# Final residual update of the second token half shared among VectorE, TensorE and ScalarE

A Trainium2 kernel in raw Bass, reviewed for correctness before it was run.

## The reference

~~~python
import math
import jax, jax.numpy as jnp
from jax import lax
import numpy as np
D_MODEL = 1024
BATCH = 1
SEQ = 512
DEPTH = 1
DEC_BATCH = 8
DEC_SEQ = 4
PAST_LEN = 4096
PAGE_SIZE = 128
D_MIX = D_MODEL
D_MLSTM = D_MIX // 2
MH = 4
DH = D_MLSTM // MH
D_S5 = D_MIX // 4
S5_CH = 16
S5_G = D_S5 // S5_CH
S5_P = 64
D_CONV = D_MIX - D_MLSTM - D_S5
CONV_W = 3
D_FF = ((8 * D_MODEL // 3 + 127) // 128) * 128
CHUNK = 64
EPS = 1e-6
SPLIT_SIZES = (D_MLSTM, D_MLSTM, D_MLSTM, D_MLSTM, MH, MH, D_S5, D_CONV, D_CONV, D_CONV)
PROJ_W = sum(SPLIT_SIZES)
kernel_name = "hymba_style_mlstm_s5_shortconv_macaron"
def _rms(x):
    xf = x.astype(jnp.float32)
    return xf * lax.rsqrt(jnp.mean(xf * xf, axis=-1, keepdims=True) + EPS)
def rmsnorm(x, g):
    return (_rms(x) * g.astype(jnp.float32)).astype(x.dtype)
def swiglu(x, w1, w3, w2):
    return (jax.nn.silu(x @ w1) * (x @ w3)) @ w2
def mlstm_chunkwise(q, k, v, ig, fg, C0, n0, m0):
    f32 = jnp.float32
    Bb, S, H, Dh = q.shape
    L = CHUNK if S % CHUNK == 0 else S
    NC = S // L
    q = q.astype(f32)
    k = k.astype(f32) * (Dh ** -0.5)
    v = v.astype(f32)
    it_all = ig.astype(f32)
    lf_all = jax.nn.log_sigmoid(fg.astype(f32))
    def to_chunks(a):
        return a.reshape((Bb, NC, L) + a.shape[2:]).swapaxes(0, 1)
    mask = jnp.tril(jnp.ones((L, L), dtype=bool))
    def step(carry, inp):
        C, n, m = carry
        qc, kc, vc, ic, lfc = inp
        bt = jnp.cumsum(lfc, axis=1).transpose(0, 2, 1)
        it = ic.transpose(0, 2, 1)
        dmat = bt[..., :, None] - bt[..., None, :] + it[..., None, :]
        dmat = jnp.where(mask, dmat, -jnp.inf)
        inter = bt + m[..., None]
        mt = jnp.maximum(jnp.max(dmat, axis=-1), inter)
        w = jnp.exp(dmat - mt[..., None])
        s_inter = jnp.exp(inter - mt)
        sqk = jnp.einsum('bthd,bshd->bhts', qc, kc) * w
        num = (jnp.einsum('bhts,bshd->bthd', sqk, vc)
               + s_inter.transpose(0, 2, 1)[..., None] * jnp.einsum('bhvk,bthk->bthv', C, qc))
        den = jnp.sum(sqk, axis=-1) + s_inter * jnp.einsum('bhk,bthk->bht', n, qc)
        h = num / jnp.maximum(jnp.abs(den), jnp.exp(-mt)).transpose(0, 2, 1)[..., None]
        m_new = mt[..., -1]
        wk = jnp.exp(bt[..., -1:] - bt + it - m_new[..., None])
        decay = jnp.exp(bt[..., -1] + m - m_new)
        C_new = decay[..., None, None] * C + jnp.einsum('bhs,bshv,bshk->bhvk', wk, vc, kc)
        n_new = decay[..., None] * n + jnp.einsum('bhs,bshk->bhk', wk, kc)
        return (C_new, n_new, m_new), h
    carry, hs = lax.scan(step, (C0.astype(f32), n0.astype(f32), m0.astype(f32)),
                         (to_chunks(q), to_chunks(k), to_chunks(v), to_chunks(it_all), to_chunks(lf_all)))
    h = hs.swapaxes(0, 1).reshape(Bb, S, H, Dh)
    return h, carry
def s5_ssm(u, a_re, a_im, log_dt, b_re, b_im, c_re, c_im, d_skip, h0_re, h0_im):
    f32 = jnp.float32
    Bb, S, _ = u.shape
    uf = u.astype(f32).reshape(Bb, S, S5_G, S5_CH)
    dt = jnp.exp(log_dt.astype(f32))[:, None]
    lre = jnp.minimum(a_re.astype(f32), -1e-4)
    lim = a_im.astype(f32)
    mag = jnp.exp(lre * dt)
    ab_re = mag * jnp.cos(lim * dt)
    ab_im = mag * jnp.sin(lim * dt)
    den = lre * lre + lim * lim
    nr = ab_re - 1.0
    fre = (nr * lre + ab_im * lim) / den
    fim = (ab_im * lre - nr * lim) / den
    bu_re = jnp.einsum('bsgc,gpc->bsgp', uf, b_re.astype(f32))
    bu_im = jnp.einsum('bsgc,gpc->bsgp', uf, b_im.astype(f32))
    x_re = fre * bu_re - fim * bu_im
    x_im = fre * bu_im + fim * bu_re
    A_re = jnp.broadcast_to(ab_re, x_re.shape)
    A_im = jnp.broadcast_to(ab_im, x_re.shape)
    def combine(e1, e2):
        a1r, a1i, b1r, b1i = e1
        a2r, a2i, b2r, b2i = e2
        return (a2r * a1r - a2i * a1i, a2r * a1i + a2i * a1r,
                a2r * b1r - a2i * b1i + b2r, a2r * b1i + a2i * b1r + b2i)
    Pr, Pi, Hr, Hi = lax.associative_scan(combine, (A_re, A_im, x_re, x_im), axis=1)
    h0r = h0_re.astype(f32)[:, None]
    h0i = h0_im.astype(f32)[:, None]
    hr = Hr + Pr * h0r - Pi * h0i
    hi = Hi + Pr * h0i + Pi * h0r
    y = jnp.einsum('bsgp,gcp->bsgc', hr, c_re.astype(f32)) - jnp.einsum('bsgp,gcp->bsgc', hi, c_im.astype(f32))
    y = y.reshape(Bb, S, D_S5) + d_skip.astype(f32) * u.astype(f32)
    return y.astype(u.dtype), hr[:, -1], hi[:, -1]
def short_conv(z, w, buf):
    S = z.shape[1]
    zp = jnp.concatenate([buf.astype(z.dtype), z], axis=1)
    y = w[0] * zp[:, 0:S]
    for j in range(1, CONV_W):
        y = y + w[j] * zp[:, j:j + S]
    return y, zp[:, -(CONV_W - 1):]
def mixer(h, w_in, ig_bias, fg_bias, s5_a_re, s5_a_im, s5_log_dt, s5_b_re, s5_b_im, s5_c_re, s5_c_im,
          s5_d, w_glu, conv_w, mix_g, w_out, C0, n0, m0, sr0, si0, cb0):
    Bb, S, _ = h.shape
    proj = h @ w_in
    idx = [int(i) for i in np.cumsum(SPLIT_SIZES)[:-1]]
    q, k, v, o, ig, fg, u, bg, cg, hc = jnp.split(proj, idx, axis=-1)
    hm, (C1, n1, m1) = mlstm_chunkwise(q.reshape(Bb, S, MH, DH), k.reshape(Bb, S, MH, DH),
                                        v.reshape(Bb, S, MH, DH), ig + ig_bias, fg + fg_bias, C0, n0, m0)
    hm = jax.nn.sigmoid(o.astype(jnp.float32)).reshape(Bb, S, MH, DH) * hm
    out_a = _rms(hm).reshape(Bb, S, D_MLSTM)
    ys, sr1, si1 = s5_ssm(u, s5_a_re, s5_a_im, s5_log_dt, s5_b_re, s5_b_im, s5_c_re, s5_c_im, s5_d, sr0, si0)
    g = jax.nn.gelu(ys)
    out_b = _rms(g * jax.nn.sigmoid(g @ w_glu))
    yc, cb1 = short_conv(cg * hc, conv_w, cb0)
    out_c = _rms(bg * yc)
    cat = (jnp.concatenate([out_a, out_b, out_c], axis=-1) * mix_g.astype(jnp.float32)).astype(h.dtype)
    return cat @ w_out, (C1, n1, m1, sr1, si1, cb1)
def block(x, ffn1_w1, ffn1_w3, ffn1_w2, ffn2_w1, ffn2_w3, ffn2_w2, norm_g, w_in, ig_bias, fg_bias,
          s5_a_re, s5_a_im, s5_log_dt, s5_b_re, s5_b_im, s5_c_re, s5_c_im, s5_d, w_glu, conv_w, mix_g, w_out,
          C0, n0, m0, sr0, si0, cb0):
    x = x + 0.5 * rmsnorm(swiglu(rmsnorm(x, norm_g[0]), ffn1_w1, ffn1_w3, ffn1_w2), norm_g[1])
    mo, st = mixer(rmsnorm(x, norm_g[2]), w_in, ig_bias, fg_bias, s5_a_re, s5_a_im, s5_log_dt, s5_b_re, s5_b_im,
                   s5_c_re, s5_c_im, s5_d, w_glu, conv_w, mix_g, w_out, C0, n0, m0, sr0, si0, cb0)
    x = x + rmsnorm(mo, norm_g[3])
    x = x + 0.5 * rmsnorm(swiglu(rmsnorm(x, norm_g[4]), ffn2_w1, ffn2_w3, ffn2_w2), norm_g[5])
    return x, st
def run_trunk(x, C0, n0, m0, sr0, si0, cb0, weights):
    new = ([], [], [], [], [], [])
    for l in range(DEPTH):
        lw = [w[l] for w in weights]
        x, st = block(x, *lw, C0[l], n0[l], m0[l], sr0[l], si0[l], cb0[l])
        for lst, s in zip(new, st):
            lst.append(s)
    return x, [jnp.stack(s) for s in new]
def setup_inputs(seed: int = 0) -> dict:
    key = jax.random.key(seed)
    ks = jax.random.split(key, 32)
    f32 = jnp.float32
    nrm = lambda k, shp, s: jax.random.normal(k, shp, f32) * s
    L = DEPTH
    a_im = jnp.broadcast_to(jnp.pi * jnp.arange(S5_P, dtype=f32), (L, S5_G, S5_P))
    fg_base = jnp.broadcast_to(jnp.linspace(3.0, 6.0, MH, dtype=f32), (L, MH))
    return {
        "x_prompt": nrm(ks[0], (BATCH, SEQ, D_MODEL), 1.0),
        "x_sample": nrm(ks[1], (DEC_BATCH, DEC_SEQ, D_MODEL), 1.0),
        "state_mlstm_C": nrm(ks[2], (L, DEC_BATCH, MH, DH, DH), 0.1),
        "state_mlstm_n": nrm(ks[3], (L, DEC_BATCH, MH, DH), 0.1),
        "state_mlstm_m": nrm(ks[4], (L, DEC_BATCH, MH), 0.5),
        "state_s5_re": nrm(ks[5], (L, DEC_BATCH, S5_G, S5_P), 0.5),
        "state_s5_im": nrm(ks[6], (L, DEC_BATCH, S5_G, S5_P), 0.5),
        "state_conv": nrm(ks[7], (L, DEC_BATCH, CONV_W - 1, D_CONV), 1.0),
        "ffn1_w1": nrm(ks[8], (L, D_MODEL, D_FF), D_MODEL ** -0.5),
        "ffn1_w3": nrm(ks[9], (L, D_MODEL, D_FF), D_MODEL ** -0.5),
        "ffn1_w2": nrm(ks[10], (L, D_FF, D_MODEL), D_FF ** -0.5),
        "ffn2_w1": nrm(ks[11], (L, D_MODEL, D_FF), D_MODEL ** -0.5),
        "ffn2_w3": nrm(ks[12], (L, D_MODEL, D_FF), D_MODEL ** -0.5),
        "ffn2_w2": nrm(ks[13], (L, D_FF, D_MODEL), D_FF ** -0.5),
        "norm_g": 1.0 + nrm(ks[14], (L, 6, D_MODEL), 0.02),
        "w_in": nrm(ks[15], (L, D_MODEL, PROJ_W), D_MODEL ** -0.5),
        "ig_bias": nrm(ks[16], (L, MH), 0.1),
        "fg_bias": fg_base + nrm(ks[17], (L, MH), 0.1),
        "s5_a_re": -0.5 + nrm(ks[18], (L, S5_G, S5_P), 0.01),
        "s5_a_im": a_im + nrm(ks[19], (L, S5_G, S5_P), 0.01),
        "s5_log_dt": jax.random.uniform(ks[20], (L, S5_G), f32, math.log(0.001), math.log(0.1)),
        "s5_b_re": nrm(ks[21], (L, S5_G, S5_P, S5_CH), (2 * S5_CH) ** -0.5),
        "s5_b_im": nrm(ks[22], (L, S5_G, S5_P, S5_CH), (2 * S5_CH) ** -0.5),
        "s5_c_re": nrm(ks[23], (L, S5_G, S5_CH, S5_P), (2 * S5_P) ** -0.5),
        "s5_c_im": nrm(ks[24], (L, S5_G, S5_CH, S5_P), (2 * S5_P) ** -0.5),
        "s5_d": nrm(ks[25], (L, D_S5), 1.0),
        "w_glu": nrm(ks[26], (L, D_S5, D_S5), D_S5 ** -0.5),
        "conv_w": nrm(ks[27], (L, CONV_W, D_CONV), CONV_W ** -0.5),
        "mix_g": 1.0 + nrm(ks[28], (L, D_MIX), 0.02),
        "w_out": nrm(ks[29], (L, D_MIX, D_MODEL), D_MIX ** -0.5),
    }
def reference(x_prompt, x_sample, state_mlstm_C, state_mlstm_n, state_mlstm_m, state_s5_re, state_s5_im,
              state_conv, ffn1_w1, ffn1_w3, ffn1_w2, ffn2_w1, ffn2_w3, ffn2_w2, norm_g, w_in, ig_bias, fg_bias,
              s5_a_re, s5_a_im, s5_log_dt, s5_b_re, s5_b_im, s5_c_re, s5_c_im, s5_d, w_glu, conv_w, mix_g, w_out):
    weights = (ffn1_w1, ffn1_w3, ffn1_w2, ffn2_w1, ffn2_w3, ffn2_w2, norm_g, w_in, ig_bias, fg_bias,
               s5_a_re, s5_a_im, s5_log_dt, s5_b_re, s5_b_im, s5_c_re, s5_c_im, s5_d, w_glu, conv_w, mix_g, w_out)
    f32 = jnp.float32
    bp = x_prompt.shape[0]
    zC = jnp.zeros((DEPTH, bp, MH, DH, DH), f32)
    zn = jnp.zeros((DEPTH, bp, MH, DH), f32)
    zm = jnp.zeros((DEPTH, bp, MH), f32)
    zs = jnp.zeros((DEPTH, bp, S5_G, S5_P), f32)
    zc = jnp.zeros((DEPTH, bp, CONV_W - 1, D_CONV), x_prompt.dtype)
    y_prompt, p_st = run_trunk(x_prompt, zC, zn, zm, zs, zs, zc, weights)
    y_sample, s_st = run_trunk(x_sample, state_mlstm_C, state_mlstm_n, state_mlstm_m,
                               state_s5_re, state_s5_im, state_conv, weights)
    return (y_prompt, y_sample, p_st[0], p_st[1], p_st[2], p_st[3], p_st[4], p_st[5],
            s_st[0], s_st[1], s_st[2], s_st[3], s_st[4], s_st[5])
_drawn_inputs = setup_inputs
def setup_inputs(seed=0):
    import zlib
    import numpy as np
    out = dict(_drawn_inputs(seed))
    spreads = {}
    factors = {}
    for name, (base, spread) in spreads.items():
        noise = np.random.default_rng([zlib.crc32(name.encode()), seed]).standard_normal(out[name].shape)
        drawn = base * np.exp(spread * noise) if base else spread * noise
        out[name] = __import__('jax').numpy.asarray(drawn.astype(out[name].dtype))
    for name, factor in factors.items():
        out[name] = (out[name] * factor).astype(out[name].dtype)
    return out
~~~

## The kernel before

This version passed the check below.

Parts that the change does not touch are left out, as marked.

~~~python
from contextlib import ExitStack
import numpy as np
import concourse.bass as bass
from concourse import mybir
F32 = mybir.dt.float32
F32R = mybir.dt.float32r
I32 = mybir.dt.int32
ALU = mybir.AluOpType
ACT = mybir.ActivationFunctionType
P = 128
D_MODEL, SEQ, DEC_BATCH, DEC_SEQ = 1024, 512, 8, 4
MH, DH, S5_G, S5_P, S5_CH, D_CONV, CONV_W = 4, 128, 16, 64, 16, 256, 3
D_FF = 2816
EPS = 1e-6
TS = DEC_BATCH * DEC_SEQ
T = SEQ + TS
HALF = T // 2
KD = D_MODEL // P
FT = D_FF // P
PARTS = (8, 8, 6)
assert sum(PARTS) == FT
UNIT = KD * P
NT = SEQ // P
NTT = NT + 1
LAST = T - P
SJ = S5_G * S5_P // P
SUB = 4
NCH = SEQ // SUB
NPOS = NCH + 1
BIG = 3.0e38
MAGIC = 12582912.0
M_GATE, M_U, M_K, M_Q, M_V, M_O, M_CG, M_HC, M_BG, M_END = 0, 1, 3, 7, 11, 15, 19, 21, 23, 25
FFN_UNITS = 2 * FT + KD * len(PARTS)
MIX_BASE = FFN_UNITS
OUT_BASE = MIX_BASE + M_END
FFN2_BASE = OUT_BASE + KD
WHOLE = 4
TAIL_N = PARTS[-1]
ENDS = ((FFN_UNITS - KD, TAIL_N, 16, MIX_BASE), (OUT_BASE, KD, 20, FFN2_BASE),
        (FFN2_BASE + FFN_UNITS - KD, TAIL_N, 40, None))
TAIL_BANKS = ((0, 1, 2, 3, 4, 5, 6, 7), (2, 3, 0, 1, 4, 5, 6, 7), (0, 1, 2, 3, 4, 5, 6, 7))
EVENTS = WHOLE + 2 * (KD - WHOLE)
COL_AT = (0, P, HALF - P)
S_VAR, S_R, S_EV = 0, 16, 24
PRM = {}
_at = 0
for _n, _w in (("norm_g", 6 * KD), ("mix_g", KD), ("conv_w", CONV_W * 2), ("s5_d", 2), ("a_re", SJ), ("a_im", SJ),
               ("log_dt", SJ), ("gate_b", 2), ("m0", DEC_BATCH), ("h0", 2 * SJ * DEC_BATCH), ("conv0", 2 * DEC_BATCH * 2),
               ("c_re", SJ * S5_CH), ("c_im", SJ * S5_CH), ("b_re", 2 * P), ("b_im", 2 * P), ("w_glu", 4 * P)):
    PRM[_n] = (_at, _at + _w)
    _at += _w
NPRM = _at
CST = {}
_at = 0
for _n, _w in (("ident", P), ("ones", 1), ("late", P), ("late_s", TS), ("own", TS), ("batch", DEC_BATCH)):
    CST[_n] = (_at, _at + _w)
    _at += _w
NCST = _at
NCST2 = MH * P + NPOS + P
MASKED = 1.0e30
PI_BELOW = 3.1415925
INV_2PI = 0.15915494309189535
C1, C2, C3 = 6.28125, 0.0019350051879882812, 3.0199159819e-07
LN2_HI, LN2_LO, LOG2E = 0.693359375, -2.12194440e-4, 1.4426950408889634
def build(nc, A):
    with ExitStack() as ctx:
        place = [(nc.sbuf_base + 31) // 32 * 32]
# ... lines 68 to 73 left out
        def sem(name):
            return ctx.enter_context(nc.semaphore(name))
        ps = ctx.enter_context(nc.psum_tensor("ps", [P, 8, 512], F32))
# ... lines 77 to 96 left out
        cst = sb("cst", [P, NCST])
        gpost = sb("gpost", [P, 3, KD])
        stat = sb("stat", [P, 64])
        s5p = sb("s5p", [P, 19, SJ])
# ... lines 101 to 119 left out
        V_AT = used[0]
# ... lines 121 to 201 left out
        cst_ = {n: cst[:, a:b] for n, (a, b) in CST.items()}
        ident, ones = cst_["ident"], cst_["ones"]
        norm_g = prm_["norm_g"].rearrange("p (n k) -> p n k", n=6)
        bbd = {"re": prm_["b_re"].rearrange("p (h s) -> p h s", h=2), "im": prm_["b_im"].rearrange("p (h s) -> p h s", h=2)}
# ... lines 206 to 210 left out
        R_G, R_F, R_E, R_B, R_GM, R_M, R_KEEP, R_BND = range(8)
        R_IN = 24
# ... lines 213 to 219 left out
        def pair(b):
            return ps[:, b:b + 2, 0:HALF]
        def ring(u):
            return wh[u % 2], wl[u % 2]
        def sq_slot(kk):
            return (act_t, dve_t)[kk // 2 % 2][:, kk % 2]
        def part(s):
            return slice(s * HALF, (s + 1) * HALF)
        def three(at, s):
            return stat[:, at + 3 * s:at + 3 * s + 3]
# ... lines 230 to 236 left out
        hi_done = sem("hi_done")
        split_done = sem("split_done")
        unit_used = sem("unit_used")
        xh_ready = sem("xh_ready")
        xl_ready = sem("xl_ready")
        a_ready = sem("a_ready")
        silu_ready = sem("silu_ready")
        h_ready = sem("h_ready")
        h_hi = sem("h_hi")
        h_lo = sem("h_lo")
        y_evac = sem("y_evac")
        ysq_ready = sem("ysq_ready")
        ysq_used = sem("ysq_used")
        xsq_ready = sem("xsq_ready")
        xsq_used = sem("xsq_used")
        x_new = sem("x_new")
        z_done = sem("z_done")
        z_evac = sem("z_evac")
        sum_done = sem("sum_done")
        var_post = sem("var_post")
        sd_ready = sem("sd_ready")
        r_ready = sem("r_ready")
        r_spread = sem("r_spread")
        r_copied = sem("r_copied")
        stat_done = sem("stat_done")
        var_ready = sem("var_ready")
        std_ready = sem("std_ready")
        rcol_ready = sem("rcol_ready")
        bc_done = sem("bc_done")
        gain_in = sem("gain_in")
        cst_in = sem("cst_in")
        prm_in = sem("prm_in")
        x_in = [sem(f"x_in{i}") for i in range(4)]
        cs_in = sem("cs_in")
        out_dma = sem("out_dma")
        m_out = sem("m_out")
        dve_chain = sem("dve_chain")
        pool_chain = sem("pool_chain")
        s5_par = sem("s5_par")
        ang_ready = sem("ang_ready")
        e_sin = sem("e_sin")
        e_ready = sem("e_ready")
        f_ready = sem("f_ready")
        t_evac = sem("t_evac")
        o_ready = sem("o_ready")
        ga = sem("ga")
        gv = sem("gv")
        masks_ready = sem("masks_ready")
        bu_s = sem("bu_s")
# ... lines 286 to 342 left out
        OUTS_N = [0]
        @block.sync
        def _(spe):
            def load(u, par, src, cols=UNIT):
                spe.wait_ge(split_done, u + 1)
                spe.dma_start(raw[par][:, 0:cols], src).then_inc(raw_full[par], 16)
            def ffn(f, u0):
                w13, w2 = A[f"w13_{f}"], A[f"w2_{f}"]
                k0 = 0
                for n in PARTS:
                    first = 0 if k0 else 1 + f
                    with spe.Fori(first, n) as i:
                        for c in range(2):
                            load(u0 + 2 * i + c, (u0 + c) % 2, w13[2 * k0 + 2 * i + c])
                    u0 += 2 * n
                    with spe.Fori(0, KD // 2) as i:
                        for c in range(2):
                            load(u0 + 2 * i + c, (u0 + c) % 2, w2[2 * i + c, :, k0 * P:(k0 + n) * P], n * P)
                    u0 += KD
                    k0 += n
            def store(dst, src):
                spe.dma_start(dst, src).then_inc(out_dma, 16)
                OUTS_N[0] += 1
            gains = slice(0, PRM["norm_g"][1])
            spe.dma_start(prm[:, gains], A["prm"][:, gains]).then_inc(gain_in, 16)
            spe.dma_start(x[:, 0:2], A["xT"][:, 0:2]).then_inc(x_in[0], 16)
            load(0, 0, A["w13_0"][0])
            for i in range(1, 4):
                spe.dma_start(x[:, 2 * i:2 * i + 2], A["xT"][:, 2 * i:2 * i + 2]).then_inc(x_in[i], 16)
                if i == 1:
                    spe.dma_start(cst[:], A["cst"]).then_inc(cst_in, 16)
            load(1, 1, A["w13_0"][1])
            spe.dma_start(prm[:, gains.stop:], A["prm"][:, gains.stop:]).then_inc(prm_in, 16)
            spe.dma_start(cst2[:], A["cst2"]).then_inc(prm_in, 16)
            spe.dma_start(bst[:], A["bst"]).then_inc(prm_in, 16)
            ffn(0, 0)
            for i in range(M_END):
                u = MIX_BASE + i
                load(u, u % 2, A["win"][i])
                if i == 9:
                    spe.wait_ge(gv, 14)
                    spe.dma_start(A["o_m"], row(R_E, SEQ - 1, T)).then_inc(m_out, 16)
                if 16 <= i < 16 + MH:
                    spe.wait_ge(ys_evac, 1)
                    spe.dma_start(cs[:, i - 16], A["cT"][:, i - 16]).then_inc(cs_in, 16)
                if i == 20:
                    spe.wait_ge(s5_out, 1)
                    store(A["o_ps5"], s5o[:])
                    store(A["o_ss5"], s5so[:])
            load(OUT_BASE, OUT_BASE % 2, A["wout"][0])
            load(OUT_BASE + 1, (OUT_BASE + 1) % 2, A["wout"][1])
            spe.wait_ge(outc_ready, 2)
            store(A["o_pconv"], zp[:, :, SEQ:SEQ + 2])
            store(A["o_sconv"], zs[:, :, :, DEC_SEQ:DEC_SEQ + 2])
            for m in range(2, KD):
                load(OUT_BASE + m, (OUT_BASE + m) % 2, A["wout"][m])
            for i in range(4):
                load(FFN2_BASE + i, (FFN2_BASE + i) % 2, A["w13_1"][i])
            spe.wait_ge(c_ready, NT)
            store(A["o_pC"], pst[:])
            spe.wait_ge(cps_used, 3)
            for h in range(MH):
                store(A["o_sC"][:, h], cs[:, h])
            ffn(1, FFN2_BASE)
            for n in range(2 * KD):
                spe.wait_ge(x_new, 4 * KD + n + 1)
                store(A["o_yT"][:, n % KD, part(n // KD)], x[:, n % KD, part(n // KD)])
            spe.wait_ge(m_out, 16)
            spe.wait_ge(out_dma, 16 * OUTS_N[0])
        @block.scalar
        def _(act):
            cnt = {"norm": 0, "xs": 0, "xf": 0, "bc": 0, "sq": 0}
            def split(u, par, half, cols=UNIT):
                act.wait_ge(raw_full[par], 16 * (half + 1))
                act.wait_ge(unit_used, u + 1)
                nc.scalar.copy(wh[par][:, 0:cols], raw[par][:, 0:cols]).then_inc(hi_done, 1)
            def split_to(u, dst, used, cols=UNIT):
                act.wait_ge(raw_full[u % 2], 16 * (u // 2 + 1))
                act.wait_ge(unit_used, used)
                nc.scalar.copy(dst[:, 0:cols], raw[u % 2][:, 0:cols]).then_inc(hi_done, 1)
            def silu(hm, s):
                act.wait_ge(a_ready, hm + 3)
                nc.scalar.activation(act_t[:, s], act_t[:, s], ACT.Silu).then_inc(silu_ready, 1)
            def hidden_hi(hm, s, mi):
                act.wait_ge(h_ready, hm + 3)
                nc.scalar.copy(hh[:, mi, :], dve_t[:, s]).then_inc(h_hi, 1)
            def angles():
                for n in range(2):
                    j = slice(n * SJ // 2, (n + 1) * SJ // 2)
                    act.wait_ge(ang_ready, n + 1)
# ... lines 433 to 436 left out
            def tables():
                act.wait_ge(tab_done, 1)
                nc.scalar.copy(vin[:].rearrange("p l h r c -> p l (h r c)"), ps[:, 4:7, :]).then_inc(tab_evac, 1)
                nc.scalar.copy(kt[:].rearrange("p h l c -> p (h l c)"), ps[:, 7, 0:2 * SUB * 32]).then_inc(tab_evac, 1)
            def ffn(f, u0, hb, inputs):
                for p, n in enumerate(PARTS):
                    half = lambda c: (u0 + c) // 2
                    done = 1
                    if p:
# ... lines 446 to 453 left out
                        if f == 0 and p == 1:
                            angles()
                    elif f == 0:
                        split(u0, u0 % 2, half(0))
                        inputs(lambda: split(u0 + 1, (u0 + 1) % 2, half(1)))
# ... lines 459 to 529 left out
            def input_copy(stage, dst):
                act.wait_ge(r_spread, 3 * stage + 1)
                to = halves(dst)
                nc.scalar.copy(to[:, :, 0:P], ps[:, 0:4:2, HALF:HALF + P])
                nc.scalar.copy(to[:, :, P:HALF], ps[:, 1:4:2, HALF:2 * HALF - P]).then_inc(r_copied, 1)
            def post_root(b, s):
                act.wait_ge(var_post, 3 * b + 2 + s)
# ... lines 537 to 543 left out
            def half_sq(b, i):
                act.wait_ge(z_evac, 8 * b + i + 1)
                act.wait_ge(ysq_used, EVENTS * b + WHOLE + i + 1)
                c = part(i // 4)
                nc.scalar.activation(act_t[:, i % 2, c], y[:, WHOLE + i % 4, c], ACT.Square).then_inc(ysq_ready, 1)
            def next_hi(b, s, kk):
                act.wait_ge(x_new, 2 * KD * b + KD * s + kk + 1)
                if b == 0 and s == 0 and kk in (0, 3, 4):
                    act.wait_ge(unit_used, ENDS[b][0] + {0: 4, 3: 5, 4: 6}[kk] + 3)
                c = part(s)
                nc.scalar.activation(xh[:, kk, c], x[:, kk, c], ACT.Copy, scale=norm_g[:, 2 + 2 * b, kk:kk + 1]).then_inc(xh_ready, 1)
            def boundary(b):
# ... lines 556 to 561 left out
                split_to(u1 + 4, w[0][0], u1 + 2 if b != 1 else u1 + 4, cols)
                split_to(u1 + 5, w[1][0], u1 + 2 if b != 1 else u1 + 4, cols)
                whole_sq(b, 2)
                split_to(u1 + 6, w[2][0], u1 + 2, cols)
                split_to(u1 + 7, w[3][0], u1 + 2, cols)
                whole_sq(b, 3)
                if b < 2:
                    split_to(u2, ring(u2)[0], u1 + 5)
                half_sq(b, 0)
                if b < 2:
                    split_to(u2 + 1, ring(u2 + 1)[0], u1 + 6)
                half_sq(b, 1)
                half_sq(b, 2)
                if b == 1:
                    act.wait_ge(side_lo, 4)
                    split_to(u2 + 2, third_w[b][0], u1 + 2)
                half_sq(b, 3)
                if b == 0:
                    split_to(u2 + 2, third_w[b][0], u1 + 2)
                post_root(b, 0)
                if b == 2:
                    for i in range(4, 8):
                        half_sq(b, i)
                    post_root(b, 1)
                    return
                half_sq(b, 4)
                for kk in range(KD):
                    next_hi(b, 0, kk)
                    if b == 0:
                        if kk < 3:
                            half_sq(b, 5 + kk)
                        if kk == 4:
                            post_root(b, 1)
                    elif kk in (1, 3, 5):
                        half_sq(b, 5 + kk // 2)
                if b == 1:
                    post_root(b, 1)
                for kk in range(KD):
                    next_hi(b, 1, kk)
                    if kk == 3:
                        split_to(u2 + 3, fourth_w[0], u1 + KD + 2)
                for kk in range(KD):
                    act.wait_ge(x_new, 2 * KD * b + KD + kk + 1)
                    input_square(kk)
                split(u2 + 4, u2 % 2, (u2 + 4) // 2)
            def x_loaded(kk):
                if kk == 0:
                    act.wait_ge(gain_in, 16)
                    act.wait_ge(split_done, 2)
# ... lines 611 to 642 left out
            def vn_copy(h):
                act.wait_ge(vt_done, h + 1)
                nc.scalar.copy(vn[:, :, h, 0:P], ps[:, (6, 7, 6, 6)[h], :].rearrange("p (a d) -> p a d", a=NT)).then_inc(vn_ready, 1)
            def gate_out(h):
                act.wait_ge(ot_done, h + 1)
# ... lines 648 to 667 left out
            def side_out(n):
                act.wait_ge(side_ready, n + 1)
                src, dst = (gl[:, n], bh[:, n]) if n < 2 else (cg[:, n - 2], xh[:, 2 + n])
                nc.scalar.copy(dst, src).then_inc(side_hi, 1)
            for s in range(4, M_END + 2):
                if 4 < s < M_END:
                    mix_split(s)
                elif s >= M_END:
                    u = OUT_BASE + s - M_END
                    split(u, u % 2, u // 2)
# ... lines 678 to 680 left out
                if s == 6:
                    act.wait_ge(bu_s, 1)
                    for g in range(4):
                        nc.scalar.copy(bus[:, :, g::4], ps[:, 4 + g, 0:4 * TS].rearrange("p (r j t) -> p r j t", r=2, t=TS))\
                            .then_inc(bus_evac, 1)
                gates(s)
                if s == 10:
                    act.wait_ge(gt_done, 1)
                    nc.scalar.copy(cols[:].rearrange("p r a h -> p (r a h)"), ps[:, 5, 0:48]).then_inc(gt_evac, 1)
                    nc.scalar.copy(sbc[:].rearrange("p h t -> p (h t)"), ps[:, 5, 128:256]).then_inc(gt_evac, 1)
                if s == 11:
                    act.wait_ge(pick_ready, 1)
                    nc.scalar.activation(wgt_s[:], wgt_s[:], ACT.Exp, scale=-1.0).then_inc(ws_exp, 1)
                if s == 15:
                    act.wait_ge(mb_done, 1)
                    nc.scalar.copy(mrow[:], ps[:, 4:8, :]).then_inc(mb_evac, 1)
                    act.wait_ge(ys_evac, 1)
                    nc.scalar.activation(gl[:], gl[:], ACT.Gelu_apprx_tanh).then_inc(gelu_ready, 1)
# ... lines 699 to 705 left out
                if s == 18:
                    vn_copy(3)
                    act.wait_ge(nat_done, 1)
                    nc.scalar.copy(kns[:], ps[:, 7, 0:P]).then_inc(nat_evac, 1)
                    nc.scalar.copy(vns[:, 0:P], ps[:, 7, P:2 * P]).then_inc(nat_evac, 1)
                    carries()
                if s in (19, 20):
# ... lines 713 to 752 left out
        def _(dve):
            V = nc.vector
# ... lines 755 to 790 left out
            def ffn(f, u0, hb, yb, inputs, between=lambda p, n: None):
                prev = None
                for p, n in enumerate(PARTS):
# ... lines 794 to 853 left out
                    yb += KD
            def scale_col(bank, width, wait_bc=True):
                n = cnt["norm"]
                cnt["norm"] += 1
# ... lines 858 to 874 left out
            def input_scale(stage):
                dve.wait_ge(sum_done, 3 * stage + 1)
                V.tensor_scalar(six(S_VAR), ps[:, 0, HALF + P:HALF + P + 6], 1.0 / D_MODEL, EPS, ALU.mult, ALU.add)\
                    .then_inc(var_post, 1)
                dve.wait_ge(sd_ready, 3 * stage + 1)
# ... lines 880 to 890 left out
            def half_evac(b, i):
                u1, n, y0, u2 = ENDS[b]
                m, c = WHOLE + i % 4, part(i // 4)
                src = ps[:, TAIL_BANKS[b][i], 0:HALF]
                if i < 4:
                    dve.wait_ge(z_done, 4 * b + i + 1)
                else:
                    dve.wait_ge(unit_used, u1 + m + 3)
                if b == 1:
                    V.tensor_copy(y[:, m, c], src).then_inc(z_evac, 1)
                else:
                    dve.wait_ge(y_evac, y0 + m - KD + 3)
                    V.tensor_tensor(y[:, m, c], src, y[:, m, c], ALU.add).then_inc(z_evac, 1)
            def sq_add(b, e):
                dve.wait_ge(ysq_ready, EVENTS * b + e + 1)
# ... lines 906 to 908 left out
                i = e - WHOLE
                c = slice(0, T) if i < 0 else part(i // 4)
                dve.wait_ge(ysq_used, EVENTS * b + e + 2)
                V.tensor_tensor(acc[:, c], acc[:, c], act_t[:, e % 2, c], ALU.add).then_inc(ysq_used, 1)
            def post_var(b, s):
                dve.wait_ge(sum_done, 3 * b + 2 + s)
                src = ps[:, TAIL_BANKS[b][6 * s], 0:3]
                if b == 1:
                    V.tensor_scalar(three(S_VAR, s), src, 1.0 / D_MODEL, EPS, ALU.mult, ALU.add).then_inc(var_post, 1)
                else:
                    V.scalar_tensor_tensor(three(S_VAR, s), src, 1.0 / D_MODEL, three(S_EV, s), ALU.mult, ALU.add)\
                        .then_inc(var_post, 1)
            def post_scale(b, s):
                dve.wait_ge(sd_ready, 3 * b + 2 + s)
                V.reciprocal(three(S_R, s), three(S_R, s)).then_inc(r_ready, 1)
            y_scaled = {}
            def post_step(b, s, k):
                c = part(s)
                if k == 0:
                    dve.wait_ge(r_spread, 3 * b + 2 + s)
                if k < KD:
                    note(V.tensor_tensor(y[:, k, c], y[:, k, c], ps[:, TAIL_BANKS[b][6 * s + 1], 0:HALF], ALU.mult))
                    y_scaled[k] = chain[0]
                if 0 < k <= KD:
                    dve.wait_ge(dve_chain, y_scaled[k - 1])
                    V.scalar_tensor_tensor(x[:, k - 1, c], y[:, k - 1, c], gpost[:, b, k - 1:k], x[:, k - 1, c], ALU.mult,
                                           ALU.add).then_inc(x_new, 1)
                if b < 2 and k > 1:
                    kk = k - 2
                    dve.wait_ge(xh_ready, 2 * KD * (b + 1) + KD * s + kk + 1)
                    V.scalar_tensor_tensor(xl[:, kk, c], x[:, kk, c], norm_g[:, 2 + 2 * b, kk:kk + 1], xh[:, kk, c].bitcast(F32),
                                           ALU.mult, ALU.subtract).then_inc(xl_ready, 1)
            def boundary(b, extra=lambda r: None):
                u1, n, y0, u2 = ENDS[b]
                w, cols = tail_w[b], n * P
                lo_part(u1 + 2, u1 % 2, cols)
                whole_evac(b, 0)
                lo_part(u1 + 3, (u1 + 3) % 2, cols)
                whole_evac(b, 1)
                extra(0)
                sq_add(b, 1)
                lo_to(u1 + 4, w[0], cols)
                lo_to(u1 + 5, w[1], cols)
                whole_evac(b, 2)
                sq_add(b, 2)
                extra(1)
                lo_to(u1 + 6, w[2], cols)
                lo_to(u1 + 7, w[3], cols)
                whole_evac(b, 3)
                sq_add(b, 3)
                extra(2)
                half_evac(b, 0)
                if b < 2:
                    lo_to(u2, ring(u2))
                half_evac(b, 1)
                sq_add(b, 4)
                if b < 2:
# ... lines 966 to 977 left out
                if b == 1:
                    half_evac(b, 4)
                for k in range(KD + 2):
                    post_step(b, 0, k)
                    if b == 1:
                        if k in (2, 4, 6):
                            half_evac(b, 4 + k // 2)
                            sq_add(b, 7 + k // 2)
                        if k == 7:
                            sq_add(b, 11)
                    else:
                        if k < 4:
                            if k:
                                sq_add(b, 7 + k)
                            half_evac(b, 4 + k)
                        if k == 4:
                            sq_add(b, 11)
                        if k == 5:
                            post_var(b, 1)
                        if k == 6:
                            post_scale(b, 1)
                if b == 1:
                    post_var(b, 1)
                    post_scale(b, 1)
                for k in range(KD + 2):
                    post_step(b, 1, k)
                if b < 2:
                    lo_to(u2 + 3, fourth_w)
                    sum_squares(KD if b == 0 else 2 * KD + 4)
                    lo_part(u2 + 4, u2 % 2)
            V.memset(stat[:, 62:64], 0.0).then_inc(split_done, 2)
            V.memset(stat[:, 57:58], 0.0).then_inc(unit_used, 2)
            V.memset(stat[:, 58:59], 0.0).then_inc(h_ready, 2)
            V.memset(stat[:, 59:60], 0.0).then_inc(y_evac, 2)
            V.memset(stat[:, 60:61], 0.0).then_inc(ysq_used, 2)
            V.memset(stat[:, 49:50], 0.0).then_inc(a_ready, 2)
            note(V.memset(stat[:, 50:51], EPS))
            note(V.memset(cbd[:], 0.0))
            def par(r):
                return s5p[:, r, :]
            def exp_to(out, src):
                link(V.tensor_scalar(par(S0), src, LOG2E, MAGIC, ALU.mult, ALU.add))
                link(V.tensor_scalar(par(S0), par(S0), -MAGIC, None, ALU.add))
                link(V.tensor_scalar(par(S0), par(S0), -126.0, 127.0, ALU.max, ALU.min))
                link(V.scalar_tensor_tensor(par(S1), par(S0), -LN2_HI, src, ALU.mult, ALU.add))
                link(V.scalar_tensor_tensor(par(S1), par(S0), -LN2_LO, par(S1), ALU.mult, ALU.add))
                link(V.tensor_scalar(par(S2), par(S1), 1.0 / 5040, None, ALU.mult))
                for c in (720, 120, 24, 6, 2, 1):
                    link(V.scalar_tensor_tensor(par(S2), par(S2), 1.0 / c, par(S1), ALU.add, ALU.mult))
# ... lines 1027 to 1033 left out
            def s5_scalars(p, n):
                if p == 0 and n == 0:
                    dve.wait_ge(prm_in, 48)
                    settle()
                    note(V.tensor_scalar(gpost[:, 0], norm_g[:, 1], 0.5, None, ALU.mult))
                    note(V.tensor_scalar(gpost[:, 1], norm_g[:, 3], 1.0, None, ALU.mult))
                    note(V.tensor_scalar(gpost[:, 2], norm_g[:, 5], 0.5, None, ALU.mult))
                    link(V.tensor_scalar(par(LRE), prm_["a_re"], -1e-4, None, ALU.min))
                    exp_to(par(DT), prm_["log_dt"])
                elif p == 0 and n == 1:
                    link(V.tensor_tensor(par(THETA), a_im, par(DT), ALU.mult))
                    link(V.tensor_tensor(par(S4), par(LRE), par(DT), ALU.mult))
                    exp_to(par(MAG), par(S4))
                elif p == 0 and n == 2:
                    link(V.tensor_scalar(par(S0), par(THETA), INV_2PI, MAGIC, ALU.mult, ALU.add))
                    link(V.tensor_scalar(par(S0), par(S0), -MAGIC, None, ALU.add))
# ... lines 1050 to 1336 left out
            for s in range(4, M_END + 2):
# ... lines 1338 to 1385 left out
                if s == 24:
                    scale_col(7, S5_G * S5_CH, wait_bc=False)
                    head_var(NT, 6, 2)
                    head_cat(0, 0)
# ... lines 1390 to 1407 left out
            head_var(3, 4, 4)
            scale_col(7, D_CONV, wait_bc=False)
            head_cat(3, 4)
            cat_low(3, 3, 5)
# ... lines 1412 to 1431 left out
        def _(pool):
            G = nc.gpsimd
# ... lines 1434 to 1528 left out
            signal(f_ready)
            pool.wait_ge(x_new, 2 * KD)
            note(G.memset(row(R_KEEP), 1.0))
            note(G.memset(row(R_BND), BIG))
# ... lines 1533 to 1590 left out
        def _(pe):
# ... lines 1592 to 1633 left out
            def post_sums(b, s):
                pe.wait_ge(ysq_used, EVENTS * b + WHOLE + 4 * s + 6)
                sums_of(s, TAIL_BANKS[b][6 * s], 0).then_inc(sum_done, 1)
            def post_spread(b, s):
                pe.wait_ge(r_ready, 3 * b + 2 + s)
                bank = TAIL_BANKS[b][6 * s + 1]
                spread_of(3 * s, bank, 0, P)
                spread_of(3 * s + 1, bank, P, P)
                spread_of(3 * s + 2, bank, 2 * P, HALF - 2 * P).then_inc(r_spread, 1)
            def input_sums(n):
                pe.wait_ge(xsq_used, n)
                sums_of(0, 0, HALF + P)
                sums_of(1, 0, HALF + P + 3).then_inc(sum_done, 1)
            def input_spread(stage):
                pe.wait_ge(r_ready, 3 * stage + 1)
                for s in range(2):
                    spread_of(3 * s, 2 * s, HALF, P)
                    spread_of(3 * s + 1, 2 * s + 1, HALF, P)
                    ins = spread_of(3 * s + 2, 2 * s + 1, HALF + P, HALF - 2 * P)
                ins.then_inc(r_spread, 1)
            def sums_inside(kk, n, stage):
                if kk == 4:
# ... lines 1656 to 1658 left out
            def enter(b, sums):
                u1, n, y0, u2 = ENDS[b]
                for s in range(2):
                    for kk in range(KD):
# ... lines 1663 to 1667 left out
                        for c, (w_hi, w_lo) in enumerate((ring(u2), ring(u2 + 1), third_w[b])):
                            if kk == 0 and s == 0:
                                pe.wait_ge(split_done, u2 + c + 3)
                            if kk == 0 and c == 2:
                                pe.wait_ge(z_evac, 8 * b + 5 + s)
                            for j, (w, a) in enumerate(((w_hi, xh), (w_hi, xl), (w_lo, xh))):
                                ins = mm(ps[:, 2 * c + s, 0:HALF], w[:, kk * P:(kk + 1) * P], a[:, kk, part(s)],
# ... lines 1675 to 1736 left out
            def token_sums(src, bank, first, last, at=0):
# ... lines 1738 to 1741 left out
                return ins
            def spread(col, bank, bank_s, col_s, more=False):
                if not more:
                    cnt["norm"] += 1
# ... lines 1746 to 1902 left out
            def numerators_sample():
# ... lines 1904 to 1910 left out
                for b in range(DEC_BATCH):
                    for h in range(MH):
                        at = 256 * h + TS * b
                        ins = mm(ps[32 * h:32 * h + 32, 6, 0:P + 1], qsd[:, at:at + TS], cs[:, h, b], start=False,
                                 stop=(b == DEC_BATCH - 1), skip_group_check=True)
                ins.then_inc(num_done, 1)
            def side_sums(bank, n):
                pe.wait_ge(xsq_used, n)
                token_sums(dve_t[:, 1], bank, True, True).then_inc(stat_done, 1)
            def turn_cat(n, a, bank):
                pe.wait_ge(cat_ready, n + 1)
                if a < NT:
                    for h in range(MH):
                        ins = nc.tensor.transpose(ps[:, bank, h * P:(h + 1) * P], so[:, a, h], ident)
                else:
                    ins = nc.tensor.transpose(ps[:, bank, 0:P], so_s[:], ident)
                ins.then_inc(ct_done, 1)
            def s5_side_spread():
# ... lines 1929 to 1949 left out
            def out_tiles(m, tiles, first, last):
                for kk in tiles:
# ... lines 1952 to 1957 left out
                    for i, (w, a) in enumerate(((wh, hi), (wh, lo), (wl, hi))):
                        for s in range(2):
                            ins = mm(ps[:, 2 * ((m + 1) % 2) + s, 0:HALF], w[(OUT_BASE + m) % 2][:, kk * P:(kk + 1) * P],
                                     a[:, s * HALF:(s + 1) * HALF], start=(first and kk == tiles[0] and i == 0),
                                     stop=(last and kk == tiles[-1] and i == 2))
                if last:
                    ins.then_inc(unit_used, 1)
            def sample_memory(r):
# ... lines 1966 to 1969 left out
                for h in range(MH):
                    t = slice(32 * h, 32 * h + 32)
                    ins = mm(ps[:, 4 + h, 0:n * (P + 1)], kns[t], vbig[t, b:b + n].rearrange("p b c -> p (b c)"), start=True, stop=True)
                ins.then_inc(cps_done, 1)
            side, heads, conv = [0, 1], [2, 3, 4, 5], [6, 7]
# ... lines 1975 to 1980 left out
            for m in range(2):
                pe.wait_ge(split_done, OUT_BASE + m + 3)
                pe.wait_ge(t_evac, M_END - 1 + m)
                out_tiles(m, side, True, False)
                if m == 0:
                    pe.wait_ge(cat_lo, 1)
                    turn_cat(3, 2, 6)
                    pe.wait_ge(cat_lo, 2)
                    side_sums(7, 2 * KD + 4)
            pe.wait_ge(on_ready, 5)
            turn_cat(4, 3, 5)
            turn_cat(1, NT, 4)
            for m in range(2):
                out_tiles(m, heads, False, False)
                if m == 0:
                    spread(16, 7, 6, 0).then_inc(bc_done, 1)
            memory(3)
            for m in range(2):
                out_tiles(m, conv, False, True)
            pe.wait_ge(c_ready, NT)
            sample_memory(0)
            for m in range(2, WHOLE):
                pe.wait_ge(split_done, OUT_BASE + m + 3)
                pe.wait_ge(y_evac, ENDS[1][2] + m + 1)
                out_tiles(m, side + heads + conv, True, True)
                sample_memory(m - 1)
            half_units(1, lambda kk: (bh[:, kk], bl[:, kk]) if kk < 2 else (xh[:, kk - 2], xl[:, kk - 2]))
            enter(1, 3 * KD + 4)
            ffn(1, FFN2_BASE, FT, 24)
            post_sums(2, 1)
            post_spread(2, 1)
def _tiles(w, rows, cols):
    return w.reshape(rows, P, cols, P).transpose(2, 1, 0, 3).reshape(cols, P, rows * P)
def _features(a):
    n = a.shape[-1] // P
    a = a.reshape(a.shape[:-1] + (n, P))
    return np.moveaxis(np.moveaxis(a, -1, 0), -1, 1)
_OUTS = {
    "o_yT": (P, KD, T), "o_pC": (P, MH, P + 1), "o_m": (MH, 1 + TS), "o_ps5": (P, 2, SJ), "o_pconv": (P, 2, 2),
    "o_sC": (P, MH, DEC_BATCH, P + 1), "o_ss5": (P, 2, SJ, DEC_BATCH),
    "o_sconv": (P, 2, DEC_BATCH, 2),
}
def _constants():
    c = np.zeros((P, NCST), np.float32)
    put = lambda n, a: c.__setitem__((slice(0, a.shape[0]), slice(*CST[n])), a)
    put("ident", np.eye(P, dtype=np.float32))
    put("ones", np.ones((P, 1), np.float32))
    put("late", np.tril(np.full((P, P), MASKED, np.float32), -1))
    own = np.full((TS, TS), MASKED, np.float32)
    for b in range(DEC_BATCH):
        a = b * DEC_SEQ
        own[a:a + DEC_SEQ, a:a + DEC_SEQ] = np.tril(np.full((DEC_SEQ, DEC_SEQ), MASKED, np.float32), -1)
    put("late_s", np.tile(own, (MH, 1)))
    put("own", np.tile(np.eye(TS, dtype=np.float32), (MH, 1)))
    put("batch", np.tile(np.repeat(np.eye(DEC_BATCH, dtype=np.float32), DEC_SEQ, axis=0), (MH, 1)))
    c2 = np.zeros((P, NCST2), np.float32)
# ... lines 2037 to 2088 left out
def kernel(**inputs):
    import concourse.bacc as bacc
    from concourse.bass_utils import run_bass_kernel_spmd as run
    arrays = _layout(inputs)
    nc = bacc.Bacc("TRN2", target_bir_lowering=False, num_devices=1)
    A = {n: nc.dram_tensor(n, a.shape, F32, kind="ExternalInput").ap() for n, a in arrays.items()}
    for n, shape in _OUTS.items():
        A[n] = nc.dram_tensor(n, shape, F32, kind="ExternalOutput").ap()
# ... lines 2097 to 2112 left out
~~~

## The change

The last boundary ends with a serial VectorE tail: scale each of eight y tiles by the norm factor, then add it into x, for the second token half. The change has VectorE form the scaled term in one instruction per tile. For six of the eight tiles, TensorE adds that term to x in PSUM with identity matmuls, and ScalarE copies the sum back to x for the store. The x contributions are preloaded into PSUM banks 0 to 5 while the statistics of the half are still being computed, so only one matmul per tile remains after scaling.

~~~diff
--- before.py
+++ after.py
@@ -39,8 +39,9 @@
 ENDS = ((FFN_UNITS - KD, TAIL_N, 16, MIX_BASE), (OUT_BASE, KD, 20, FFN2_BASE),
         (FFN2_BASE + FFN_UNITS - KD, TAIL_N, 40, None))
 TAIL_BANKS = ((0, 1, 2, 3, 4, 5, 6, 7), (2, 3, 0, 1, 4, 5, 6, 7), (0, 1, 2, 3, 4, 5, 6, 7))
 EVENTS = WHOLE + 2 * (KD - WHOLE)
+BY_PE = 6
 COL_AT = (0, P, HALF - P)
 S_VAR, S_R, S_EV = 0, 16, 24
 PRM = {}
 _at = 0
@@ -257,8 +258,11 @@
         sd_ready = sem("sd_ready")
         r_ready = sem("r_ready")
         r_spread = sem("r_spread")
         r_copied = sem("r_copied")
+        t_ready = sem("t_ready")
+        added = sem("added")
+        y_out = sem("y_out")
         stat_done = sem("stat_done")
         var_ready = sem("var_ready")
         std_ready = sem("std_ready")
         rcol_ready = sem("rcol_ready")
@@ -404,9 +408,14 @@
             for h in range(MH):
                 store(A["o_sC"][:, h], cs[:, h])
             ffn(1, FFN2_BASE)
             for n in range(2 * KD):
-                spe.wait_ge(x_new, 4 * KD + n + 1)
+                if n < KD:
+                    spe.wait_ge(x_new, 4 * KD + n + 1)
+                elif n < KD + BY_PE:
+                    spe.wait_ge(y_out, n - KD + 1)
+                else:
+                    spe.wait_ge(x_new, 4 * KD + n - BY_PE + 1)
                 store(A["o_yT"][:, n % KD, part(n // KD)], x[:, n % KD, part(n // KD)])
             spe.wait_ge(m_out, 16)
             spe.wait_ge(out_dma, 16 * OUTS_N[0])
         @block.scalar
@@ -582,8 +591,11 @@
                 if b == 2:
                     for i in range(4, 8):
                         half_sq(b, i)
                     post_root(b, 1)
+                    for m in range(BY_PE):
+                        act.wait_ge(added, m + 1)
+                        nc.scalar.copy(x[:, m, part(1)], ps[:, TAIL_BANKS[b][m], 0:HALF]).then_inc(y_out, 1)
                     return
                 half_sq(b, 4)
                 for kk in range(KD):
                     next_hi(b, 0, kk)
@@ -937,8 +949,20 @@
                     kk = k - 2
                     dve.wait_ge(xh_ready, 2 * KD * (b + 1) + KD * s + kk + 1)
                     V.scalar_tensor_tensor(xl[:, kk, c], x[:, kk, c], norm_g[:, 2 + 2 * b, kk:kk + 1], xh[:, kk, c].bitcast(F32),
                                            ALU.mult, ALU.subtract).then_inc(xl_ready, 1)
+            def final_steps():
+                dve.wait_ge(r_spread, 9)
+                c, r = part(1), ps[:, TAIL_BANKS[2][7], 0:HALF]
+                for k in range(KD):
+                    ins = V.scalar_tensor_tensor(y[:, k, c], y[:, k, c], gpost[:, 2, k:k + 1], r, ALU.mult, ALU.mult)
+                    if k < BY_PE:
+                        ins.then_inc(t_ready, 1)
+                    else:
+                        note(ins)
+                settle()
+                for k in range(BY_PE, KD):
+                    V.tensor_tensor(x[:, k, c], x[:, k, c], y[:, k, c], ALU.add).then_inc(x_new, 1)
             def boundary(b, extra=lambda r: None):
                 u1, n, y0, u2 = ENDS[b]
                 w, cols = tail_w[b], n * P
                 lo_part(u1 + 2, u1 % 2, cols)
@@ -998,8 +1022,11 @@
                             post_scale(b, 1)
                 if b == 1:
                     post_var(b, 1)
                     post_scale(b, 1)
+                if b == 2:
+                    final_steps()
+                    return
                 for k in range(KD + 2):
                     post_step(b, 1, k)
                 if b < 2:
                     lo_to(u2 + 3, fourth_w)
@@ -2006,10 +2033,20 @@
                 sample_memory(m - 1)
             half_units(1, lambda kk: (bh[:, kk], bl[:, kk]) if kk < 2 else (xh[:, kk - 2], xl[:, kk - 2]))
             enter(1, 3 * KD + 4)
             ffn(1, FFN2_BASE, FT, 24)
+            def carry(m):
+                mm(ps[:, TAIL_BANKS[2][m], 0:HALF], ident, x[:, m, part(1)], start=True, stop=False)
+            pe.wait_ge(z_evac, 22)
+            for m in range(4):
+                carry(m)
             post_sums(2, 1)
+            for m in range(4, BY_PE):
+                carry(m)
             post_spread(2, 1)
+            for m in range(BY_PE):
+                pe.wait_ge(t_ready, m + 1)
+                mm(ps[:, TAIL_BANKS[2][m], 0:HALF], ident, y[:, m, part(1)], start=False, stop=True).then_inc(added, 1)
 def _tiles(w, rows, cols):
     return w.reshape(rows, P, cols, P).transpose(2, 1, 0, 3).reshape(cols, P, rows * P)
 def _features(a):
     n = a.shape[-1] // P
~~~

## The check

The check is the build for the chip, then a run in the instruction-level simulator with its race detector on. The run must end, and the outputs must be finite and agree with the reference within bounds. The ways it can end:

A. it passes
B. a data race: two accesses to the same memory (SBUF, PSUM or DRAM) that nothing orders, a PSUM bank conflict among them
C. a semaphore race: a wait that different increments can meet, or an increment or clear that is not ordered with a wait and can change what the wait sees
D. deadlock or hang: instructions wait on each other for ever, whether the build finds the cycle, the simulator stops, or the run times out
E. NaN or inf turns up in an output or on the way
F. wrong values: finite, but they differ from the reference by more than the check allows
G. a read of memory that was never written or still holds another tile's data, or an access out of bounds
H. the build refuses the kernel: no space, an operand or instruction that the hardware rules do not allow, or a check of the builder such as low-precision accumulation
I. the chip stops the program with an error

## The review, before the run

**PSUM banks 0 to 5, the new accumulators.** `carry(m)` writes `ps[:, TAIL_BANKS[2][m], 0:HALF]` with `start=True`. Since `TAIL_BANKS[2]` is the identity order, this fills banks 0 to 5. The only wait before carries 0 to 3 is `pe.wait_ge(z_evac, 22)`. Each boundary raises `z_evac` by eight, so 22 is 16 + 6, which means `half_evac(2, 5)` is done. That frees the z data of banks 0 to 5, but z data is not all these banks hold.

- **Bank 0** also holds the first half's sums. `post_var(2, 0)` reads them, and the `r_ready` that `post_spread(2, 0)` waits for comes after that read. Safe.
- **Bank 1** also holds the first half's spread norm factor: `bank = TAIL_BANKS[b][6 * s + 1]` with s = 0 is bank 1, columns 0 to 271. VectorE reads it in `post_step(2, 0, k)` for every k from 0 to 7, through `ps[:, TAIL_BANKS[b][6 * s + 1], 0:HALF]`.
- **Banks 2 to 5** hold only z data, covered by the wait.

**VectorE order in `boundary(2)`.** The loop runs `post_step(b, 0, k)`, and for k < 4 then `half_evac(b, 4 + k)`. So `half_evac(2, 5)` comes after `post_step(2, 0, 1)` and before `post_step(2, 0, 2)`, and `z_evac` reaches 22 there. Six reads of bank 1, for k = 2 to 7, are still to come.

TensorE may then run `carry(0)` and `carry(1)` at once. `carry(1)` replaces the norm factor with `x[:, 1, part(1)]` while VectorE still multiplies by it.

Nothing later closes this gap. `post_sums(2, 1)` waits for `ysq_used` 38, raised by `sq_add(b, 11)` at k = 4, but it stands after carries 0 to 3. Even `r_ready` 9, raised at k = 6, precedes the k = 7 read. No TensorE wait on `x_new` or `dve_chain` is added. In the old code the next TensorE writes went to banks 6 and 7, so no such wait was needed.

This is an unordered write against reads of the same PSUM bytes. It is also a TensorE write and a VectorE read on one bank and its quadrants, which the Trainium skill's PSUM page says the hardware does not arbitrate. Without a detector, those of y tiles 2 to 7 of the first half that are read after `carry(1)` would be scaled by x values and come out wrong. With the race detector on, the race should be reported first.

**Other checks.**
- `x_new`: 32 before the last boundary, 40 after its first half, 42 after two additions in `final_steps`. The last two stores wait for 41 and 42. Safe.
- `t_ready`, `added` and `y_out` each reach six, with waits 1 to 6 in order. Safe.
- `r_spread` 9 is the last spread, in bank 7, which no carry touches. Sums are in bank 6. Safe.
- ScalarE overwrites x only after `added`. That increment is on the second matmul, behind the carry that read x. Safe.
- `final_steps` rewrites y after `r_spread` 9, downstream of all the squares. Tiles 6 and 7 pass through `note` and `settle()` before the addition. Safe.
- No wait cycle: everything needed for `z_evac` 22 is issued by TensorE earlier, and the later chain runs forward.
- Shape: 272 fp32 columns fit one bank. The scaling instruction has one PSUM tensor input.
- Numerics: an identity matmul of x and y should agree closely if both are plain fp32, as their uses suggest. The body of `mm` is not shown.

**Least trusted place:** `pe.wait_ge(z_evac, 22)` before `carry(1)`. A wait for the first half's last bank 1 read, or another bank for that carry, would be needed.

A 3%, B 87%, C 1%, D 1%, E 1%, F 4%, G 1%, H 2%, I 0%

Forecast: B

## The result

The version failed with a data race.

~~~text
PsumBankConflict: PSUM bank conflict (core 0): PE WRITE(ps) and the earlier DVE READ(ps) both use PSUM bank 1, partitions 0-31, and nothing orders them: the earlier instruction is DVE instruction #911 and engine PE is only synchronized with DVE instructions through #906. Two engines may not access one 2048-byte PSUM bank within the same 32-partition quadrant at the same time, reads included and whether or not their bytes overlap (here partitions 0-127 on DVE and 0-127 on PE): the bank is one single-ported RAM per partition and the hardware does not arbitrate. On trn2 the NEFF runs to completion and NRT reports TRAINIUM_NC_ERROR_TYPE_PSUM_COLLISION (NRT_EXEC_COMPLETED_WITH_ERR, code 1004), a colliding read can return corrupted data and a colliding Activation or DVE write is mostly dropped; measured for every pairing of a PE write, an Activation read or write and a DVE read or write in one block, clean across quadrants and across banks. Order the two with a semaphore wait, or put them on different banks. (neuron-cc's scheduler fences such pairs, in a pass concourse does not run; Tile serializes the accesses to each PSUM bank.)
Prior Instruction I-3898 : DVE TensorTensor out=[dt.float32@y_60_set+1632:[[4352, 128], [1, 272]]] in=[dt.float32@y_60_set+1632:[[4352, 128], [1, 272]], dt.float32@ps_set+512:[[4096, 128], [1, 272]]] op=AluOpType.mult  update:S[dve_chain]++1
Current Instruction I-9450 :  PE Matmult out=[dt.float32@ps_set+512:[[4096, 128], [1, 272]]] in=[dt.float32@x_49_set+816:[[4352, 128], [1, 272]], dt.float32@cst_66_set:[[329, 128], [1, 128]]] start_tensor_calc=True stop_tensor_calc=False tile_size=(128, 128) tile_position=(0, 0) 
~~~

## The repair

A later version passed the same check. Against the failing version:

~~~diff
--- before.py
+++ after.py
@@ -34,19 +34,20 @@
 MIX_BASE = FFN_UNITS
 OUT_BASE = MIX_BASE + M_END
 FFN2_BASE = OUT_BASE + KD
 WHOLE = 4
 TAIL_N = PARTS[-1]
 ENDS = ((FFN_UNITS - KD, TAIL_N, 16, MIX_BASE), (OUT_BASE, KD, 20, FFN2_BASE),
         (FFN2_BASE + FFN_UNITS - KD, TAIL_N, 40, None))
 TAIL_BANKS = ((0, 1, 2, 3, 4, 5, 6, 7), (2, 3, 0, 1, 4, 5, 6, 7), (0, 1, 2, 3, 4, 5, 6, 7))
 EVENTS = WHOLE + 2 * (KD - WHOLE)
-BY_PE = 6
+LAST_BANKS = (0, 2, 3, 4, 5, 6)
+BY_PE = len(LAST_BANKS)
 COL_AT = (0, P, HALF - P)
 S_VAR, S_R, S_EV = 0, 16, 24
 PRM = {}
 _at = 0
 for _n, _w in (("norm_g", 6 * KD), ("mix_g", KD), ("conv_w", CONV_W * 2), ("s5_d", 2), ("a_re", SJ), ("a_im", SJ),
                ("log_dt", SJ), ("gate_b", 2), ("m0", DEC_BATCH), ("h0", 2 * SJ * DEC_BATCH), ("conv0", 2 * DEC_BATCH * 2),
                ("c_re", SJ * S5_CH), ("c_im", SJ * S5_CH), ("b_re", 2 * P), ("b_im", 2 * P), ("w_glu", 4 * P)):
     PRM[_n] = (_at, _at + _w)
     _at += _w
@@ -588,19 +589,19 @@
                 if b == 0:
                     split_to(u2 + 2, third_w[b][0], u1 + 2)
                 post_root(b, 0)
                 if b == 2:
                     for i in range(4, 8):
                         half_sq(b, i)
                     post_root(b, 1)
                     for m in range(BY_PE):
                         act.wait_ge(added, m + 1)
-                        nc.scalar.copy(x[:, m, part(1)], ps[:, TAIL_BANKS[b][m], 0:HALF]).then_inc(y_out, 1)
+                        nc.scalar.copy(x[:, m, part(1)], ps[:, LAST_BANKS[m], 0:HALF]).then_inc(y_out, 1)
                     return
                 half_sq(b, 4)
                 for kk in range(KD):
                     next_hi(b, 0, kk)
                     if b == 0:
                         if kk < 3:
                             half_sq(b, 5 + kk)
                         if kk == 4:
                             post_root(b, 1)
@@ -2029,29 +2030,30 @@
             for m in range(2, WHOLE):
                 pe.wait_ge(split_done, OUT_BASE + m + 3)
                 pe.wait_ge(y_evac, ENDS[1][2] + m + 1)
                 out_tiles(m, side + heads + conv, True, True)
                 sample_memory(m - 1)
             half_units(1, lambda kk: (bh[:, kk], bl[:, kk]) if kk < 2 else (xh[:, kk - 2], xl[:, kk - 2]))
             enter(1, 3 * KD + 4)
             ffn(1, FFN2_BASE, FT, 24)
             def carry(m):
-                mm(ps[:, TAIL_BANKS[2][m], 0:HALF], ident, x[:, m, part(1)], start=True, stop=False)
+                mm(ps[:, LAST_BANKS[m], 0:HALF], ident, x[:, m, part(1)], start=True, stop=False)
             pe.wait_ge(z_evac, 22)
             for m in range(4):
                 carry(m)
             post_sums(2, 1)
-            for m in range(4, BY_PE):
-                carry(m)
+            carry(4)
+            pe.wait_ge(var_post, 9)
+            carry(5)
             post_spread(2, 1)
             for m in range(BY_PE):
                 pe.wait_ge(t_ready, m + 1)
-                mm(ps[:, TAIL_BANKS[2][m], 0:HALF], ident, y[:, m, part(1)], start=False, stop=True).then_inc(added, 1)
+                mm(ps[:, LAST_BANKS[m], 0:HALF], ident, y[:, m, part(1)], start=False, stop=True).then_inc(added, 1)
 def _tiles(w, rows, cols):
     return w.reshape(rows, P, cols, P).transpose(2, 1, 0, 3).reshape(cols, P, rows * P)
 def _features(a):
     n = a.shape[-1] // P
     a = a.reshape(a.shape[:-1] + (n, P))
     return np.moveaxis(np.moveaxis(a, -1, 0), -1, 1)
 _OUTS = {
     "o_yT": (P, KD, T), "o_pC": (P, MH, P + 1), "o_m": (MH, 1 + TS), "o_ps5": (P, 2, SJ), "o_pconv": (P, 2, 2),
     "o_sC": (P, MH, DEC_BATCH, P + 1), "o_ss5": (P, 2, SJ, DEC_BATCH),
~~~

## Which parts matter

Each of these was run through the same check:

- only the part of the repair at lines 43 to 43 (from `BY_PE = 6`) of the failing version: failed with a data race, as before
- only the part of the repair at lines 2043 to 2044 (from `for m in range(4, BY_PE):`) of the failing version: failed with a data race, as before
- the repair without its part at lines 597 to 597 (from `nc.scalar.copy(x[:, m, part(1)], ps[:, TAIL_BANKS[b][m], 0:HALF]).then`) of the failing version: gave wrong values ("output 0 (1, 512, 1024): relative error 7.439e-01 (under 2e-2 is asked for); farthest at (0, 345, 405): -6.703057289123535 for 3.683319091796875 / output 1 (8, 4, 1024): relative error 1.083e+00 (under 2e-2 is asked for); farthest at (0, 2, 737): -1.3581321239471436 for 6.997774600982666 / output 2 (1, 1, 4, 128, 128): relative error 6.623e-06 (under 2e-2 is asked for); farthest at (0, 0, 3, 111, 22): 0.6128274202346802 for 0.6128369569778442")
- the repair without its part at lines 2038 to 2038 (from `mm(ps[:, TAIL_BANKS[2][m], 0:HALF], ident, x[:, m, part(1)], start=Tru`) of the failing version: failed with a data race, as before
- the repair without its part at lines 2043 to 2044 (from `for m in range(4, BY_PE):`) of the failing version: failed with a data race ("PsumBankConflict: PSUM bank conflict (core 0): DVE READ(ps) and the earlier PE WRITE(ps) both use PSUM bank 6, partitions 0-31, and nothing orders them: the earlier instruction is PE instruction #8472 and engine DVE is only synchronized with PE instructions through #8470. Two engines may not access one 2048-byte PSUM bank within the same 32-partition quadrant at the same time, reads included and whether or not their bytes overlap (here partitions 0-127 on PE and 0-127 on DVE): the bank is one single-ported RAM per partition and the hardware does not arbi")

## Why

**The fault.** Three lines meet in PSUM bank 1.

- `post_spread(2, 0)` puts the first half's norm factor in `TAIL_BANKS[b][6 * s + 1]`, which for s = 0 is bank 1.
- VectorE multiplies by that bank in `post_step(2, 0, k)` for k = 0 to 7.
- The new `carry(1)` writes `ps[:, TAIL_BANKS[2][m], 0:HALF]` with m = 1, also bank 1. The one wait the change puts before it is `pe.wait_ge(z_evac, 22)`.

**The count.** `z_evac` stands at 16 when boundary 2 begins. `half_evac(2, 5)` raises it to 22. In the loop that call follows `post_step(2, 0, 1)`, so the reads for k = 2 to 7 are still ahead when TensorE is released. The wait covers the z data of banks 0 to 5 but not the factor that shares bank 1.

**The message agrees.** A row of `y` is 4352 elements, or eight tiles of 544.

- `y_60_set+1632` is tile 3, first half, so the read is `post_step(2, 0, 3)`.
- `x_49_set+816` is 544 + 272, which is `x[:, 1, part(1)]`.
- `ps_set+512` is bank 1.

If #906 is `half_evac(2, 5)`, the printed code gives the k = 2 multiply, the addition of tile 1 into x in the same step, `sq_add(2, 9)`, `half_evac(2, 6)` and the k = 3 multiply. That makes the last one #911.

**The repair.** `LAST_BANKS = (0, 2, 3, 4, 5, 6)` leaves bank 1 out, and the carry, the accumulation and the ScalarE copy all use it. This cures the race: no carry touches the bank that holds the live factor.

Bank 6 takes the place of bank 1, and it holds the second half's sums. `pe.wait_ge(var_post, 9)` holds `carry(5)` until `post_var(2, 1)` has read them, since that call raises `var_post` to 3·2 + 2 + 1 = 9.

**What the part runs decide.**
- The definition alone changes no bank in use and races as before.
- The new wait alone also races as before, because `carry(1)` still goes to bank 1.
- The repair without the carry line fails with a data race. Its text is not printed. The code leaves `carry(1)` in bank 1.
- The repair without the `var_post` part races in bank 6: VectorE is synchronized through PE #8470, and the earlier write is #8472. That fits the sums, `carry(4)` and `carry(5)` in order. The wait therefore serves the new bank and has no part in the original race.
- The repair without the ScalarE line gives wrong values, because the copies read banks 0 to 5 while the sums lie in `LAST_BANKS`. That line keeps the three uses in step and does not act on the race.
- The repair without the accumulation line was not run on its own.

**Other cures, not run.** TensorE could keep bank 1 and wait for `x_new` 40 before `carry(1)`. That wait would have to stand after `post_sums(2, 1)`. VectorE runs `post_var(b, 1)` at k = 5 and there waits for `sum_done`, so a TensorE wait for the k = 6 and k = 7 reads placed ahead of the sums would deadlock.

**Not settled.** The evidence does not show why the report names the k = 3 read rather than the k = 2 one. It also does not show how far the outputs would have been off.

## On a chip

It can do harm on a chip. The Trainium skill's PSUM page reports that a TensorE write against a VectorE read on one bank and quadrant, when they overlap, ends with status 1004 and mostly wrong read data; the tool message gives the same status and says a colliding read can return corrupted data. By the code, a read that comes after the write, even without overlap in time, would multiply y by x values instead of the norm factor.

## The review in hindsight

The review named the right cause and letter. The deciding step was to ask what else the banks hold: "z data is not all these banks hold". It found bank 1 as the home of the first half's factor and then placed `z_evac` 22 between `post_step(2, 0, 1)` and the reads for k = 2 to 7. The tool's bank 1 and tile 3 read fall inside that range.

One flaw lies in the closing remedy: "A wait for the first half's last bank 1 read, or another bank for that carry, would be needed." It gives no place for the wait. Put where the review points, before `carry(1)` and so ahead of `post_sums(2, 1)`, it would form a cycle: `post_var(b, 1)` at k = 5 needs `sum_done`, while the reads for k = 6 and 7, which TensorE would be waiting for, come after it on VectorE. The other remedy, another bank, also needs the carry ordered after the read of the second half's sums if the bank is 6, as the part run without `var_post` shows. The review had itself noted "Sums are in bank 6."

## What to carry to other kernels

When a change puts new data in a PSUM bank, list every tenant of that bank, including short-lived statistics and spread factors: order the new write after the last access of each tenant whose bytes it overwrites, and before or after every other access by another engine to the same bank and quadrant. A semaphore that proves one tenant gone need not cover another. When the cure is a move to a different bank, make the same list for the new bank, and change the writer, the accumulator and the reader together. One of them left on the old bank gave a race in one run and wrong values in another.
